# A change to a kernel

A Trainium2 kernel in Tile. Each change is traced through the code before it is run; then its result is given, and at the end why.

## The inputs

From the reference program:

~~~python
D_MODEL = 1024
BATCH = 1
SEQ = 2048
DEPTH = 1
HEAD_DIM = 64
FOX_HEADS = D_MODEL // (2 * HEAD_DIM)
FOX_WIDTH = FOX_HEADS * HEAD_DIM
MLA_HEADS = D_MODEL // (2 * HEAD_DIM)
MLA_NOPE_DIM = 64
MLA_ROPE_DIM = 32
MLA_QK_DIM = MLA_NOPE_DIM + MLA_ROPE_DIM
MLA_V_DIM = 64
MLA_WIDTH = MLA_HEADS * MLA_V_DIM
MIX_WIDTH = FOX_WIDTH + MLA_WIDTH
Q_LORA_RANK = 3 * D_MODEL // 8
KV_LORA_RANK = D_MODEL // 4
D_FF = 4 * D_MODEL
BLOCK_Q = 128
ROPE_THETA = 10000.0
EPS = 1e-6
OFF_FQ = 0
OFF_FK = OFF_FQ + FOX_WIDTH
OFF_FV = OFF_FK + FOX_WIDTH
OFF_FF = OFF_FV + FOX_WIDTH
OFF_CQ = OFF_FF + FOX_HEADS
OFF_CKV = OFF_CQ + Q_LORA_RANK
OFF_KR = OFF_CKV + KV_LORA_RANK
IN_COLS = OFF_KR + MLA_ROPE_DIM
kernel_name = "hymba_fox_mla_hybrid_block"
_drawn_inputs = setup_inputs
def setup_inputs(seed: int = 0) -> dict:
    key = jax.random.key(seed)
    ks = jax.random.split(key, 16)
    f32 = jnp.float32
    def w(k, shape, fan_in):
        return jax.random.normal(k, shape, f32) * (fan_in ** -0.5)
    def gain(k, shape):
        return 1.0 + 0.02 * jax.random.normal(k, shape, f32)
    x = jax.random.normal(ks[0], (BATCH, SEQ, D_MODEL), f32)
    offsets = jax.random.randint(ks[1], (BATCH, 1), 0, 64, dtype=jnp.int32)
    positions = jnp.arange(SEQ, dtype=jnp.int32)[None, :] + offsets
    return {
        "x": x,
        "positions": positions,
        "attn_norm_g": gain(ks[2], (DEPTH, D_MODEL)),
        "w_in": w(ks[3], (DEPTH, D_MODEL, IN_COLS), D_MODEL),
        "b_forget": 3.0 + 0.5 * jax.random.normal(ks[4], (DEPTH, FOX_HEADS), f32),
        "q_norm_g": gain(ks[5], (DEPTH, Q_LORA_RANK)),
        "w_uq": w(ks[6], (DEPTH, Q_LORA_RANK, MLA_HEADS * MLA_QK_DIM), Q_LORA_RANK),
        "kv_norm_g": gain(ks[7], (DEPTH, KV_LORA_RANK)),
        "w_ukv": w(ks[8], (DEPTH, KV_LORA_RANK, MLA_HEADS * (MLA_NOPE_DIM + MLA_V_DIM)), KV_LORA_RANK),
        "fox_out_g": gain(ks[9], (DEPTH, FOX_WIDTH)),
        "mla_out_g": gain(ks[10], (DEPTH, MLA_WIDTH)),
        "w_o": w(ks[11], (DEPTH, MIX_WIDTH, D_MODEL), MIX_WIDTH),
        "mlp_norm_g": gain(ks[12], (DEPTH, D_MODEL)),
        "w_up": w(ks[13], (DEPTH, D_MODEL, D_FF), D_MODEL),
        "w_down": w(ks[14], (DEPTH, D_FF, D_MODEL), D_FF),
        "final_norm_g": gain(ks[15], (D_MODEL,)),
    }
def setup_inputs(seed=0):
    import zlib
    import numpy as np
    out = dict(_drawn_inputs(seed))
    spreads = {}
    factors = {'q_norm_g': 4.874,
     'kv_norm_g': 3.222,
     'fox_out_g': 5.255,
     'mla_out_g': 5.031,
     'mlp_norm_g': 3.81,
     'final_norm_g': 2.856}
    for name, (base, spread) in spreads.items():
        noise = np.random.default_rng([zlib.crc32(name.encode()), seed]).standard_normal(out[name].shape)
        drawn = base * np.exp(spread * noise) if base else spread * noise
        out[name] = __import__('jax').numpy.asarray(drawn.astype(out[name].dtype))
    for name, factor in factors.items():
        out[name] = (out[name] * factor).astype(out[name].dtype)
    return out
~~~

## The kernel

This version passes the check below. Parts that the changes do not touch are left out, as marked.

~~~python
import math
from contextlib import ExitStack
import concourse.bass as bass
import concourse.tile as tile
from concourse import mybir
from concourse._compat import with_exitstack
F32 = mybir.dt.float32
F32R = mybir.dt.float32r
BF16 = mybir.dt.bfloat16
I32 = mybir.dt.int32
AF = mybir.ActivationFunctionType
ALU = mybir.AluOpType
AX = mybir.AxisListType
PSUM = bass.MemoryType.PSUM
DRAM = bass.MemoryType.DRAM
P = 128
D = 1024
S = 2048
NT = S // P
KD = D // P
HD = 64
H = 8
ROPE = 32
QKD = 96
RQ = 384
RKV = 256
FF = 4096
EPS = 1e-6
FC = 512
NC = FF // FC
OFF_FQ, OFF_FK, OFF_FV, OFF_FF, OFF_CQ, OFF_CKV, OFF_KR = 0, 512, 1024, 1536, 1544, 1928, 2184
IN_COLS = 2216
NEG = -1.0e30
TWO_PI_PARTS = (6.28125, 0.0019340515136718750, 1.255623e-06)
RND = 12582912.0
def f32v(ap):
    return ap.bitcast(F32)
@with_exitstack
def block_kernel(ctx, tc, x, positions, attn_norm_g, w_in, b_forget, q_norm_g, w_uq, kv_norm_g, w_ukv,
# ... lines 40 to 43 left out
    w_in, w_uq, w_ukv, w_o, w_up, w_down = (
        w.rearrange("o a b -> (o a) b") for w in (w_in, w_uq, w_ukv, w_o, w_up, w_down))
    cst = ctx.enter_context(tc.tile_pool(name="cst", bufs=1))
    sml = ctx.enter_context(tc.tile_pool(name="sml", bufs=4))
    drm = ctx.enter_context(tc.tile_pool(name="drm", bufs=1, space=DRAM))
    def scratch(name, shape):
        return drm.tile(shape, F32, name=name)
    ident = cst.tile([P, P], F32, name="ident")
    nc.sync.dma_start(ident, consts[:, 0:P])
    identb = cst.tile([P, P], BF16, name="identb")
    nc.vector.tensor_copy(identb, ident)
    maskb = cst.tile([P, P], BF16, name="maskb")
    mhalf = cst.tile([P, 16], F32, name="mhalf")
    nc.vector.memset(mhalf, -0.5)
    onecol = cst.tile([P, 1], F32, name="onecol")
    nc.vector.memset(onecol, 1.0)
    def bcast(pool, src, n, name):
        t = pool.tile([P, n], F32, name=name)
        nc.sync.dma_start(t, src.broadcast_to([P, n]))
        return t
    def rstd(ssq, n, w=1):
        v = sml.tile([P, 4], F32, name="rs_v")[:, 0:w]
        nc.vector.tensor_scalar(v, ssq, 1.0 / n, EPS, ALU.mult, ALU.add)
        y = sml.tile([P, 4], F32, name="rs_y")[:, 0:w]
        nc.gpsimd.tensor_tensor(y, v, mhalf[:, 0:w], ALU.pow)
        t = sml.tile([P, 4], F32, name="rs_t")[:, 0:w]
        nc.vector.tensor_tensor(t, y, y, ALU.mult)
        nc.vector.tensor_tensor(t, t, v, ALU.mult)
        nc.vector.tensor_scalar(t, t, -0.5, 1.5, ALU.mult, ALU.add)
        r = sml.tile([P, 4], F32, name="rs_r")[:, 0:w]
        nc.vector.tensor_tensor(r, y, t, ALU.mult)
        return r
    def split_ps(hi, lo, ps, scale=None):
        if scale is None:
            nc.scalar.activation(hi, ps, AF.Copy)
            nc.vector.tensor_tensor(lo, ps, f32v(hi), ALU.subtract)
        else:
            nc.scalar.activation(hi, ps, AF.Copy, scale=scale)
            nc.vector.scalar_tensor_tensor(lo, ps, scale, f32v(hi), ALU.mult, ALU.subtract)
    def split_w(hi, lo, raw, eng="pool"):
        if eng == "pool":
            nc.gpsimd.tensor_scalar(hi, raw, 1.0, 1.0, ALU.mult, ALU.mult)
        else:
            nc.scalar.activation(hi, raw, AF.Copy)
        nc.vector.tensor_tensor(lo, raw, f32v(hi), ALU.subtract)
    waiting = []
    WB = 3
    DEFER_X, DEFER_C = 2, 3
    def later(n, f):
        waiting.append([n, f])
    def flush(all_=True):
        while True:
            due = [w for w in waiting if all_ or w[0] <= 0]
            if not due:
                return
            waiting.remove(due[0])
            due[0][1]()
    def mm3(ps, lhs, rhs, nk):
        for k in range(nk):
            lh, ll = lhs(k)
            rh, rl = rhs(k)
            nc.tensor.matmul(ps, lh, rh, start=(k == 0), stop=False)
            nc.tensor.matmul(ps, lh, rl, start=False, stop=False)
            nc.tensor.matmul(ps, ll, rh, start=False, stop=(k == nk - 1))
        for w in waiting:
            w[0] -= 1
    def opd(w, sl=slice(None)):
        return lambda k: (w[0][:, k, sl], w[1][:, k, sl])
    def opd4(w, sl=slice(None)):
        return lambda k: (w[0][k // 4][:, k % 4, sl], w[1][k // 4][:, k % 4, sl])
    def tk(i):
        return slice(i * P, (i + 1) * P)
    fq = [scratch(f"fq{i}", [H, HD, S]) for i in range(2)]
# ... lines 117 to 129 left out
    class Slots:
        def __init__(self, name, n):
            self.name, self.free, self.held, self.pools = name, [], {}, []
            self.add(n)
        def add(self, n):
            n0 = len(self.pools)
            self.pools += [ctx.enter_context(tc.tile_pool(name=f"{self.name}{n0 + i}", bufs=1)) for i in range(n)]
            self.free += range(n0, n0 + n)
        def get(self, shape, dt=F32R):
            n = self.free.pop(0)
            t = self.pools[n].tile(shape, dt, name=f"{self.name}_{n}")
            self.held[id(t)] = t, n
            return t
        def put(self, *tiles):
            for t in tiles:
                self.free.append(self.held.pop(id(t))[1])
        def ring(self, shape, dt=F32R):
            t = self.get(shape, dt)
            self.put(t)
            return t
    s8 = Slots("big", 8)
    def load_parts(kind, h, tiles, parts):
        a, b, c, d, v = tiles
        ld = nc.sync.dma_start
# ... lines 154 to 171 left out
        if v is not None:
            load_v(kind, h, v, tt)
    def load_v(kind, h, v, tt):
        nc.sync.dma_start(f32v(v[:, tt]), (fv if kind == "fox" else mv).rearrange("(t p) h d -> h p t d", p=P)[h, :, tt])
    def load_decay(h, c, d):
        nc.gpsimd.memset(f32v(c[HD:HD + 2]), 1.0)
        nc.sync.dma_start(f32v(d[HD:HD + 2, :]).rearrange("i (t k) -> i t k", k=P),
                          fb.rearrange("i (t h) k -> h i t k", h=H)[h])
    def passes(kind, a, b, c, d):
        if kind == "fox":
            return [(a, b, P), (c, d, HD + 2)]
        return [(a, b, QKD), (a, d, QKD), (c, b, QKD)]
    with ExitStack() as es:
        pa = es.enter_context(tc.tile_pool(name="pa", bufs=1))
        pw = es.enter_context(tc.tile_pool(name="pw", bufs=2))
        pst = es.enter_context(tc.tile_pool(name="pst", bufs=2))
        ptp = es.enter_context(tc.tile_pool(name="ptp", bufs=2, space=PSUM))
        pmm = es.enter_context(tc.tile_pool(name="pmm", bufs=4, space=PSUM))
        cc = pa.tile([P, 3 * P + 16], F32, name="cc")
        nc.sync.dma_start(cc, consts[:, P:])
        cum_u = cc[:, 0:P]
        cum_x = cc[:, P:2 * P]
        inv_freq = cc[:, 3 * P:]
        nc.vector.tensor_copy(maskb, cc[:, 2 * P:3 * P])
        cos2 = pa.tile([P, NT, ROPE], F32, name="cos2")
        sinm = pa.tile([P, NT, ROPE], F32, name="sinm")
        krf = pa.tile([P, NT, 40], F32, name="krf")
        def rope_tables(pool):
            pos_i = pool.tile([P, NT], I32, name="pos_i")
            nc.sync.dma_start(pos_i, positions.rearrange("b (t p) -> p (b t)", p=P))
            pos = pool.tile([P, NT], F32, name="pos")
            nc.vector.tensor_copy(pos, pos_i)
            ang = pool.tile([P, NT, 16], F32, name="ang")
            nc.vector.tensor_tensor(ang, pos.unsqueeze(2).broadcast_to([P, NT, 16]),
                                    inv_freq.unsqueeze(1).broadcast_to([P, NT, 16]), ALU.mult)
            n = pool.tile([P, NT, 16], F32, name="rope_n")
            r = pool.tile([P, NT, 16], F32, name="rope_r")
            for quarter in (0, 1):
# ... lines 210 to 217 left out
                nc.vector.tensor_scalar(r, r, 3.1415925, -3.1415925, ALU.min, ALU.max)
                dst = cos2 if quarter else sinm
                nc.scalar.activation(dst[:, :, 16:32], r, AF.Sin)
                nc.vector.tensor_scalar(dst[:, :, 0:16], dst[:, :, 16:32], 1.0 if quarter else -1.0, None, ALU.mult)
        g_att = bcast(pa, attn_norm_g, D, "g_att")
        g_q = bcast(pa, q_norm_g, RQ, "g_q")
        g_kv = bcast(pa, kv_norm_g, RKV, "g_kv")
        b_f = bcast(pa, b_forget, H, "b_f")
        junk = pa.tile([P, D], F32, name="junk")
        def prep(g):
            hi, lo = ([s8.get([P, 4, 512]) for _ in range(2)] for _ in range(2))
            for i in range(4):
                t = 4 * g + i
                xt = pst.tile([P, D], F32, name="xt")
                nc.sync.dma_start(xt, x[t * P:(t + 1) * P, :])
                ssq = sml.tile([P, 1], F32, name="ssq")
                nc.scalar.activation(junk, xt, AF.Square, accum_out=ssq)
                r = rstd(ssq, D)
                nc.vector.scalar_tensor_tensor(xt, xt, r, g_att, ALU.mult, ALU.mult)
                def turn(i=i, xt=xt):
                    tp = ptp.tile([P, KD, P], F32, name="tp")
                    for k in range(KD):
                        nc.tensor.transpose(tp[:, k], xt[:, tk(k)], ident)
                    for n in range(2):
                        split_ps(hi[n][:, :, tk(i)], lo[n][:, :, tk(i)], tp[:, 4 * n:4 * n + 4])
                if g == 0:
                    turn()
                else:
                    later(DEFER_X * (i + 1), turn)
            return hi, lo
        def load_w(n, nk, src):
            parts = []
            step = max(1, 1024 // n)
            for p0 in range(0, nk, 4):
                p1 = min(nk, p0 + 4)
                hi = pw.tile([P, p1 - p0, n], F32R, name="w_hi", bufs=WB)
                lo = pw.tile([P, p1 - p0, n], F32R, name="w_lo", bufs=WB)
                parts.append((hi, lo))
                for k0 in range(p0, p1, step):
                    k1 = min(p1, k0 + step)
                    raw = pw.tile([P, k1 - k0, n], F32, name="w_raw", bufs=3)
# ... lines 259 to 267 left out
        def wop(w, sl=slice(None)):
            return lambda k: (w[k // 4][0][:, k % 4, sl], w[k // 4][1][:, k % 4, sl])
# ... lines 270 to 272 left out
        def load_in(*cols):
            def src(k0, k1):
                o, r = 0, []
                for c0, cn in cols:
                    r.append((o, win[:, k0:k1, c0:c0 + cn]))
                    o += cn
                return r
            return load_w(sum(c[1] for c in cols), KD, src)
        def to_cT(i, cn, nk, dst):
            tp = ptp.tile([P, nk, P], F32, name="tp")
            for k in range(nk):
                nc.tensor.transpose(tp[:, k], cn[:, k * P:(k + 1) * P], ident)
            split_ps(dst[0][:, :, tk(i)], dst[1][:, :, tk(i)], tp)
        def latents(g, hT):
            cq = [pa.tile([P, 3, 512], F32R, name=f"cq{i}") for i in range(2)]
            ck = [pa.tile([P, 2, 512], F32R, name=f"ck{i}") for i in range(2)]
            for w, n, nn, gg, dst in ((load_in((OFF_CQ, RQ)), RQ, RQ, g_q, cq),
                                      (load_in((OFF_CKV, 288), (OFF_FF, 8)), RKV, 296, g_kv, ck)):
                for i in range(4):
                    ps = pmm.tile([P, 512], F32, name="mm")
                    mm3(ps[:, 0:nn], opd4(hT, tk(i)), wop(w), KD)
                    ssq = sml.tile([P, 1], F32, name="ssq")
                    nc.scalar.activation(junk[:, 0:n], ps[:, 0:n], AF.Square, accum_out=ssq)
                    r = rstd(ssq, n)
                    cn = pst.tile([P, n], F32, name="cn", bufs=4)
# ... lines 298 to 303 left out
        def store_rows(ps, sc, dst, h0, g):
            sh = pst.tile([P, 512], F32R, name="st_hi", bufs=3)
            sl = pst.tile([P, 512], F32R, name="st_lo", bufs=3)
            split_ps(sh, sl, ps, sc)
            for s, dd in ((sh, dst[0]), (sl, dst[1])):
                nc.scalar.dma_start(dd[h0:h0 + 2, :, g * 512:(g + 1) * 512].rearrange("h d s -> (h d) s"), f32v(s))
        def store_v(ps, n, dst, t, h0):
            st = pst.tile([P, n, 2 * HD], F32R, name="st_v", bufs=3)
            split_ps(st[:, :, 0:HD], st[:, :, HD:2 * HD], ps.rearrange("p (h d) -> p h d", d=HD))
            nc.scalar.dma_start(dst[t * P:(t + 1) * P, h0:h0 + n, :], f32v(st))
        def fox_qk(g, hT, c):
            w = load_in((256 * c, 256))
            dst, sc = (fq, 0.125) if c < 2 else (fk, None)
            for m in range(2):
                ps = pmm.tile([P, 512], F32, name="mm")
                mm3(ps, wop(w, tk(m)), opd4(hT), KD)
                store_rows(ps, sc, dst, (4 * c + 2 * m) % H, g)
                flush(False)
        def fox_v(g, hT, c):
            w = load_in((OFF_FV + 256 * c, 256))
            for i in range(4):
                ps = pmm.tile([P, 512], F32, name="mm")
                mm3(ps[:, 0:256], opd4(hT, tk(i)), wop(w), KD)
                store_v(ps[:, 0:256], 4, fv, 4 * g + i, 4 * c)
                flush(False)
        def rotary_keys(g):
            ts4 = slice(4 * g, 4 * g + 4)
            kro = pst.tile([P, 4, ROPE], F32, name="kro", bufs=1)
            krt = pst.tile([P, 4, ROPE], F32, name="krt", bufs=1)
# ... lines 333 to 336 left out
            pk = ptp.tile([P, P], F32, name="tp")
            nc.tensor.transpose(pk, kro.rearrange("p t r -> p (t r)"), ident)
            kh = pst.tile([P, P], F32R, name="kh", bufs=1)
            kl = pst.tile([P, P], F32R, name="kl", bufs=1)
# ... lines 341 to 343 left out
        def forget_gates(pf):
            def tl(name, dt=F32):
                return pf.tile([P, P], dt, name=name)
# ... lines 347 to 366 left out
            pt = ptp.tile([P, 512], F32, name="tp")
# ... lines 368 to 370 left out
            pF = ptp.tile([P, 512], F32, name="tp")
# ... lines 372 to 378 left out
        def mla_rows(g, c, nk, src, dst, sc):
            w = load_w(512, nk, lambda k0, k1: [(0, src[:, k0:k1, :, 0:HD])])
            for m in range(4):
                ps = pmm.tile([P, 512], F32, name="mm")
                mm3(ps, wop(w, tk(m)), opd(c), nk)
                store_rows(ps, sc, dst, 2 * m, g)
                flush(False)
        def mla_v(g, ck):
            w = load_w(512, 2, lambda k0, k1: [(0, ukv[:, k0:k1, :, HD:2 * HD])])
            for i in range(4):
                ps = pmm.tile([P, 512], F32, name="mm")
                mm3(ps, opd(ck, tk(i)), wop(w), 2)
                store_v(ps, H, mv, 4 * g + i, 0)
                flush(False)
        def mla_qrope(g, cq):
            w = load_w(256, 3, lambda k0, k1: [(0, uq[:, k0:k1, :, HD:QKD])])
            pr = ptp.tile([P, 2, 512], F32, name="tp")
            for i in range(4):
                t = 4 * g + i
                ps = pmm.tile([P, 512], F32, name="mm")
                mm3(ps[:, 0:256], opd(cq, tk(i)), wop(w), 3)
                pq = ps[:, 0:256].rearrange("p (h r) -> p h r", r=ROPE)
                ro = pst.tile([P, H, ROPE], F32, name="ro", bufs=4)
                rt = pst.tile([P, H, ROPE], F32, name="rt")
                def tb(a):
                    return a.unsqueeze(1).broadcast_to([P, H, a.shape[-1]])
# ... lines 405 to 407 left out
                nc.gpsimd.tensor_tensor(ro, ro, rt, ALU.add)
                def turn(i=i, ro=ro):
                    for q in range(2):
                        nc.tensor.transpose(pr[:, q, tk(i)], ro[:, 4 * q:4 * q + 4].rearrange("p h r -> p (h r)"), ident)
                later(2, turn)
                flush(False)
            def store():
                for q in range(2):
                    sh = pst.tile([P, 512], F32R, name="st_hi", bufs=3)
                    sl = pst.tile([P, 512], F32R, name="st_lo", bufs=3)
                    split_ps(sh, sl, pr[:, q], mscale)
                    nc.scalar.dma_start(mr[0][q, :, g * 512:(g + 1) * 512], f32v(sh))
                    nc.scalar.dma_start(mr[1][q, :, g * 512:(g + 1) * 512], f32v(sl))
            later(2, store)
        hT = prep(0)
        with tc.tile_pool(name="prope", bufs=1) as prope:
            rope_tables(prope)
        for g in range(4):
# ... lines 426 to 436 left out
            if g == 3:
                with tc.tile_pool(name="pfg", bufs=1) as pf:
# ... lines 439 to 452 left out
    go = cst.tile([P, KD], F32, name="go")
    nc.sync.dma_start(go[:, 0:4], fox_out_g.rearrange("o (k p) -> p (o k)", p=P))
    nc.sync.dma_start(go[:, 4:8], mla_out_g.rearrange("o (k p) -> p (o k)", p=P))
    QB = 4
    s8.add(8)
    s4 = Slots("mid", 18)
    big = s8.ring
    def mid(shape, dt=F32):
        return s4.ring(shape, dt)
    with ExitStack() as es:
        sma = es.enter_context(tc.tile_pool(name="sma", bufs=4))
# ... lines 464 to 466 left out
        pss = es.enter_context(tc.tile_pool(name="pss", bufs=2, space=PSUM))
        pspt = es.enter_context(tc.tile_pool(name="pspt", bufs=4, space=PSUM))
        def load_head(kind, h):
            if (kind, h) == ("fox", 0):
                tiles = first
# ... lines 472 to 486 left out
        def cuts(t):
            n = t + 1
            nch = -(-n // 8)
            ends = [0]
            for c in range(nch):
                ends.append(ends[-1] + (n - ends[-1]) // (nch - c))
            return [(a * P, b * P) for a, b in zip(ends, ends[1:])]
        def score_steps(head, qb, st):
# ... lines 495 to 497 left out
            negm = sma.tile([P, QB, nch], F32, name=f"negm{nch}")
            lsum = sma.tile([P, QB, nch], F32, name=f"lsum{nch}")
            fac = sma.tile([P, QB, nch], F32, name=f"fac{nch}")
            steps = []
            def step(j, c):
                t = QB * qb + j
                k0, k1 = cuts(t)[c]
                w = k1 - k0
                prob = mid([P, 1024])
                st["p"][j].append((k0, prob))
                nb = 1 if w <= 512 else 2
                wb = w // nb
                ps = pss.tile([P, 2, 512], F32, name="ps_s")
                qs = slice(t * P, (t + 1) * P)
                wm = max(wb, 256)
                for i in range(nb):
                    kb = k0 + i * wb
                    for n, (l, r, rows) in enumerate(ops):
                        nc.tensor.matmul(ps[:, i, 0:wm], l[0:rows, qs], r[0:rows, kb:kb + wm], start=(n == 0),
                                         stop=(n == len(ops) - 1))
                        if n == 0 and kb + wb == (t + 1) * P:
                            nc.tensor.matmul(ps[:, i, wb - P:wb], identb, maskb, start=False, stop=False)
                src = ps[:, 0:nb, 0:wb]
                nc.vector.tensor_reduce(negm[:, j, c:c + 1], src, AX.XY, ALU.max, negate=True)
                nc.scalar.activation(prob[:, 0:w].rearrange("p (b w) -> p b w", b=nb), src, AF.Exp,
                                     bias=negm[:, j, c:c + 1], accum_out=lsum[:, j, c:c + 1])
                if c == nch - 1:
                    norm(j)
            def norm(j):
                rl = sma.tile([P, 1], F32, name="rl")
                if nch == 1:
                    nc.vector.reciprocal(rl, lsum[:, j])
                else:
                    m = sma.tile([P, 1], F32, name="mmin")
                    nc.vector.tensor_reduce(m, negm[:, j], AX.X, ALU.min)
                    nc.scalar.activation(fac[:, j], negm[:, j], AF.Exp, scale=-1.0, bias=m)
                    l2 = sma.tile([P, nch], F32, name=f"l2{nch}")
                    l1 = sma.tile([P, 1], F32, name="l1")
# ... lines 536 to 545 left out
        def value_steps(head, row0, qb, st):
# ... lines 547 to 550 left out
            def step(kt):
                j0 = max(0, kt - QB * qb)
                o0 = j0 * P
                ps = pspt.tile([P, 512], F32, name="ps_t")
                for j in range(j0, QB):
                    k0, prob = [p for p in st["p"][j] if p[0] <= kt * P][-1]
                    nc.tensor.transpose(ps[:, j * P:(j + 1) * P], prob[:, kt * P - k0:(kt + 1) * P - k0], ident)
                if len(due) == 3:
                    due[0]()
                n = turns[0] = (turns[0] + 1) % 3
                hi, lo = place[2 * n], place[2 * n + 1]
                split_ps(hi[:, o0:], lo[:, o0:], ps[:, o0:])
                parts[kt] = hi, lo, o0
                due.append(lambda: product(kt))
            def product(kt):
                if kt not in parts:
                    return
                due.pop(0)
                if kt == 0:
                    st["o"] = pspt.tile([P, 512], F32, name="ps_t")
                hi, lo, o0 = parts.pop(kt)
                nc.tensor.matmul(st["o"][:, o0:], v[:, kt, :], hi[:, o0:], start=(kt == 0), stop=False)
                nc.tensor.matmul(st["o"][:, o0:], v[:, kt, :], lo[:, o0:], start=False, stop=(kt == nk - 1))
                if kt == nk - 1:
                    o1 = f32v(place[6])
                    nc.scalar.activation(o1, st["o"], AF.Copy)
                    o2 = f32v(place[7][0:HD])
                    nc.sync.dma_start(o2, o1[HD:P])
                    nc.gpsimd.tensor_tensor(o2, o2, o1[0:HD], ALU.add)
                    nc.sync.dma_start(mixT[row0:row0 + HD, qb * 512:(qb + 1) * 512], o2)
            for kt in range(nk):
                steps.append((lambda kt=kt: step(kt), lambda kt=kt: product(kt)))
            return steps
        order = []
        for i in range(4 * H + 2):
            if i < 4 * H:
                order.append(("fox", i // 4, i % 4))
            if i >= 2:
                order.append(("mla", (i - 2) // 4, (i - 2) % 4))
        SLACK, BEHIND = 14, 9
        queue, heads, at, at_v = [], {}, 0, 0
        def add(when, f):
            queue.append((when, len(queue), f))
        for n, (kind, h, qb) in enumerate(order):
            unit = {}
            def start(kind=kind, h=h, qb=qb, unit=unit, n=n):
                if kind not in heads or heads[kind][0] != h:
                    heads[kind] = h, load_head(kind, h)
                row0 = (0 if kind == "fox" else 512) + h * HD
                unit["s"] = score_steps(heads[kind][1], qb, unit)
                unit["v"] = value_steps(heads[kind][1], row0, qb, unit)
            add(at, start)
            nch = qb // 2 + 1
            b = at
            for j in range(QB):
                for c in range(nch):
                    add(b, lambda i=j * nch + c, u=unit: u["s"][i]())
                    b += (QB * qb + j + 1) / nch
            at += sum(QB * qb + j + 1 for j in range(QB))
            b = max(at + SLACK, at_v)
            for kt in range(QB * qb + QB):
                add(b, lambda i=kt, u=unit: u["v"][i][0]())
                add(b + BEHIND, lambda i=kt, u=unit: u["v"][i][1]())
                b += min(QB, QB * qb + QB - kt)
            at_v = b
        for _, _, f in sorted(queue, key=lambda q: q[:2]):
            f()
        for t, sl in zip(room, (s8, s4, s4)):
            sl.put(t)
    ORDER = [("A11", "B11"), ("A12", "B21"), ("S1", "T1"), ("S2", "T2"), ("A22", "T4"), ("S3", "T3"), ("S4", "B22")]
    pz = ctx.enter_context(tc.tile_pool(name="pz", bufs=1))
    COMB = {"S1": ("A21", "A22", ALU.add, "A22"), "S3": ("A11", "A21", ALU.subtract, "A21"),
            "S2": ("S1", "A11", ALU.subtract, "A11"), "S4": ("A12", "S2", ALU.subtract, "A12"),
            "T1": ("B12", "B11", ALU.subtract, "B11"), "T3": ("B22", "B12", ALU.subtract, "B12"),
            "T2": ("B22", "T1", ALU.subtract, "B22"), "T4": ("B21", "T2", ALU.subtract, "B21")}
    ssq2 = pz.tile([P, NT], F32, name="ssq2")
    pc = ctx.enter_context(tc.tile_pool(name="pc", bufs=4, space=PSUM))
    def bank2():
        return pc.tile([P, 2, 512], F32, name="mm")
    def split(slots, shape, raw, eng=None):
        hi, lo = slots.get(shape), slots.get(shape)
        split_to(hi, lo, raw, eng)
        return hi, lo
    def split_to(hi, lo, raw, eng=None):
        nc.scalar.activation(hi, raw, AF.Copy)
        (eng or nc.vector).tensor_tensor(lo, raw, f32v(hi), ALU.subtract)
    def combine(raws, q, eng=None):
        a, b, op, place = COMB[q]
        (eng or nc.gpsimd).tensor_tensor(raws[place], raws[a], raws[b], op)
        raws[q] = raws.pop(place)
    wo = []
    for k2 in range(KD // 2):
        wh, wl = s8.get([P, 2, D]), s8.get([P, 2, D])
        for k in (2 * k2, 2 * k2 + 1):
            raw = mid([P, D])
            nc.sync.dma_start(raw, w_o[k * P:(k + 1) * P, :])
            nc.gpsimd.tensor_scalar(wh[:, k % 2], raw, go[:, k:k + 1], 1.0, ALU.mult, ALU.mult)
            nc.vector.scalar_tensor_tensor(wl[:, k % 2], raw, go[:, k:k + 1], f32v(wh[:, k % 2]), ALU.mult, ALU.subtract)
        wo.append((wh, wl))
    g_m = pz.tile([P, D], F32, name="g_m")
    nc.sync.dma_start(g_m, mlp_norm_g.broadcast_to([P, D]))
    def fetch(t, first):
        mt = s4.get([P, KD, P], F32)
        nc.sync.dma_start(mt, mixT.rearrange("(k p) s -> p k s", p=P)[:, :, tk(t)])
        sq = s4.get([P, KD, P], F32)
        nc.scalar.activation(sq, mt, AF.Square)
        nc.gpsimd.tensor_tensor(sq[:, 0::2], sq[:, 0::2], sq[:, 1::2], ALU.add)
        nc.gpsimd.tensor_tensor(sq[:, 0::4], sq[:, 0::4], sq[:, 2::4], ALU.add)
        mh, ml = s4.get([P, KD, P]), s4.get([P, KD, P])
        nc.scalar.activation(mh, mt, AF.Copy)
        nc.vector.tensor_tensor(ml, mt, f32v(mh), ALU.subtract)
        s4.put(mt)
        st = [mh, ml]
        def stats():
            pr = bank2()
            for g in range(2):
                nc.tensor.matmul(pr[:, 0, g:g + 1], sq[:, 4 * g], onecol, start=True, stop=True)
            s4.put(sq)
            st.append(rstd(pr[:, 0, 0:2], 512, 2))
        later(0 if first else 3, stats)
        return st
    TS, PLAINS = ("T1", "T3", "T2", "T4"), ("B11", "B21", "B22")
    UNITS = TS + tuple((q, i) for q in PLAINS for i in range(2))
    xraw = [{q: s8.get([P, 4, 512], F32) for q in TS}, {}]
    xs = [{"B11": [s8.get([P, 4, 512]) for _ in range(2)]}, {}]
    def turn(b, j, ha, hb):
        ta, tb = bank2(), bank2()
        for h, tp in ((hb, tb), (ha, ta)):
            for k in range(KD):
                nc.tensor.transpose(tp[:, k // 4, tk(k % 4)], h[:, tk(k)], ident)
        s4.put(ha, hb)
        b11, b21, b12, b22 = ta[:, 0], ta[:, 1], tb[:, 0], tb[:, 1]
        kept = []
        def pair(u, dt):
            t = s4.ring([P, 2, 512], dt)
            kept.append((u, t))
            return [t[:, 0], t[:, 1]]
        if b == 0:
            t1, t3, t2, t4 = (xraw[0][q][:, j] for q in TS)
            p11 = [t[:, j] for t in xs[0]["B11"]]
        else:
            (t1, t3), (t2, t4) = pair(0, F32), pair(2, F32)
            p11 = pair(4, F32R)
        p21, p22 = pair(6, F32R), pair(8, F32R)
        tt = nc.vector.tensor_tensor
        nc.scalar.activation(t3, b12, AF.Copy)
        for p_, q in ((p22, b22), (p11, b11), (p21, b21)):
            nc.scalar.activation(p_[0], q, AF.Copy)
        tt(t1, t3, b11, ALU.subtract)
        tt(t3, b22, t3, ALU.subtract)
        tt(t2, b22, t1, ALU.subtract)
        tt(t4, b21, t2, ALU.subtract)
        for p_, q in ((p22, b22), (p11, b11), (p21, b21)):
            tt(p_[1], q, f32v(p_[0]), ALU.subtract)
        for u, t in kept:
            nc.scalar.dma_start(xd[b, u:u + 2, :, j].rearrange("q p c -> p q c"), f32v(t))
    def x_load(b, *qs):
        for q in qs:
            if q in TS:
                xraw[b][q] = t = s8.get([P, 4, 512], F32)
                nc.sync.dma_start(t, xd[b, UNITS.index(q)])
            else:
                xs[b][q] = [s8.get([P, 4, 512]) for _ in range(2)]
                for i, t in enumerate(xs[b][q]):
                    nc.sync.dma_start(f32v(t), xd[b, UNITS.index((q, i))])
    def x_split(b, *qs):
        for q in qs:
            t = xraw[b].pop(q)
            xs[b][q] = split(s8, [P, 4, 512], t)
            s8.put(t)
    wraw, wu = [{} for _ in range(2 * NC)], [{} for _ in range(2 * NC)]
    def up_load(s):
        c = s % NC
        for q in ("A11", "A22", "A21", "A12"):
            i, j = int(q[1]) - 1, int(q[2]) - 1
            wraw[s][q] = t = s4.get([P, 4, 256], F32)
            nc.sync.dma_start(t, w_up[j * 512:(j + 1) * 512, c * FC + 256 * i:c * FC + 256 * (i + 1)]
                              .rearrange("(k p) f -> p k f", p=P))
    def up_prep(s, step):
        raws = wraw[s]
        q = ("A11", "A22", "A12", "S1", "S2", "S3", "S4")[step]
        wu[s][q] = split(s4, [P, 4, 256], raws[q])
        if step == 1:
            combine(raws, "S1")
            combine(raws, "S3")
        elif step == 2:
            combine(raws, "S2")
        elif step == 3:
            combine(raws, "S4")
        if step > 2:
            s4.put(raws.pop(q))
# ... lines 742 to 744 left out
    hold = None
    for n, t in enumerate(seq):
# ... lines 747 to 750 left out
        xt = s4.get([P, D], F32)
        nc.sync.dma_start(xt, x[tk(t), :])
        for g in range(2):
            ps = bank2()
            for half in range(2):
                hs = slice(half * 512, (half + 1) * 512)
                mm3(ps[:, half], lambda k: (mh[:, 4 * g + k], ml[:, 4 * g + k]),
                    lambda k: (wo[2 * g + k // 2][0][:, k % 2, hs], wo[2 * g + k // 2][1][:, k % 2, hs]), 4)
                flush(False)
            nc.vector.scalar_tensor_tensor(xt, ps.rearrange("p h d -> p (h d)"), r2[:, g:g + 1], xt, ALU.mult, ALU.add)
        s4.put(mh, ml)
        hn = s4.get([P, D], F32)
        nc.scalar.activation(hn, xt, AF.Square, accum_out=ssq2[:, t:t + 1])
        nc.scalar.dma_start(x2d[tk(t), :], xt)
        nc.vector.scalar_tensor_tensor(hn, xt, rstd(ssq2[:, t:t + 1], D), g_m, ALU.mult, ALU.mult)
        s4.put(xt)
        if n % 2:
            later(3, lambda b=t // 8, j=t % 4, ha=hold, hb=hn: turn(b, j, ha, hb))
        hold = hn
        if n == 11:
            x_load(0, "B21")
        if n == 13:
            up_load(0)
        if n == 15:
            up_prep(0, 0)
            up_prep(0, 1)
    for w in wo:
        s8.put(*w)
    up_prep(0, 2)
    x_split(0, "T1")
    up_prep(0, 3)
    x_split(0, "T2")
    G_AT = {"A11": 0, "A21": 1, "A12": 2, "A22": 3}
    draw, dn, held = ([{} for _ in range(2 * NC)] for _ in range(3))
    def down_load(s, *qs):
        b, c = divmod(s, NC)
        for q in qs:
            draw[s][q] = t = s4.get([P, 2, 512], F32)
            if q[0] == "A":
                nc.sync.dma_start(t, gd[b, c, G_AT[q]])
            else:
                i, j = int(q[1]) - 1, int(q[2]) - 1
                nc.sync.dma_start(t, w_down[c * FC + 256 * i:c * FC + 256 * (i + 1), 512 * j:512 * (j + 1)]
                                  .rearrange("(k p) d -> p k d", p=P))
    def plain(s):
        return s == 2 * NC - 1
    PLAIN = [("A11", "B11"), ("A22", "B22"), ("A12", "B21"), ("A21", "B12")]
    def index(s, q):
        return next(i for i, o in enumerate(PLAIN if plain(s) else ORDER) if q in o)
# ... lines 800 to 815 left out
    def down_free_raw(s, *qs):
        for q in qs:
            s4.put(draw[s].pop(q))
    def down_free(s, i):
        s8.put(*held[s].pop(i))
        for q in ORDER[i]:
            if (q, "slot") in dn[s]:
                s4.put(dn[s].pop((q, "slot")))
    def down_start(s):
        down_load(s, "A11", "B11", "A22", "B22")
        if s:
            down_load(s, "A21", "B12")
    def down_prep(s, step):
        r = draw[s]
        if plain(s):
            if step == 2:
                down_load(s, "A12", "B21")
            if step in (0, 1, 3, 4):
                qs = PLAIN[(0, 1, None, 2, 3)[step]]
                down_split(s, *qs)
                down_free_raw(s, *qs)
        elif step == 0:
            if not s:
                down_load(s, "A21", "B12")
            down_split(s, "A11", "B11")
            combine(r, "T1")
        elif step == 1:
            down_split(s, "A22", "B22")
            for q in ("S1", "T3", "S3", "T2"):
                combine(r, q)
        elif step == 2:
            down_load(s, "A12", "B21")
            combine(r, "S2")
        elif step == 3:
            down_split(s, "A12", "B21")
            combine(r, "S4")
            combine(r, "T4")
        else:
            qs = (("S1", "T1"), ("S2", "T2"), ("S3", "T3"), ("T4", "S4"))[step - 4]
            down_split(s, *qs)
            down_free_raw(s, *qs)
    LO_POOL = ("S3", "T2", "S4")
    macc = {}
    junk = pz.tile([P, 512], BF16, name="junk2")
    def rows(d, b, half, right):
        r0 = 1024 * b + 512 * half
        return d[r0:r0 + 512, 512 * right:512 * right + 512].rearrange("(j p) d -> p j d", p=P)
    def m_init(b, n):
        i, half, right = ((1, 0, 0), (4, 1, 0), (6, 0, 1))[n]
        macc[b, i] = t = s8.get([P, 4, 512], F32)
        nc.sync.dma_start(t, rows(x2d, b, half, right))
    def out_store(b, c, q, t):
        nc.scalar.dma_start(gd[b, c, q], t)
    def x_next(i):
        if i == 0:
            x_load(1, "B11")
        elif i == 1:
            x_load(1, "B21")
        elif i == 2:
            x_load(1, "T1", "T2")
        elif i == 3:
            x_split(1, "T1")
        elif i == 4:
            x_split(1, "T2")
            x_load(1, "T4")
        elif i == 5:
            x_load(1, "T3")
            x_split(1, "T4")
        else:
            x_split(1, "T3")
            x_load(1, "B22")
    uv = cc2 = None
    pend = []
    for s in range(2 * NC):
# ... lines 890 to 895 left out
        for i, (qa, qb) in enumerate(ORDER):
            wh, wl = wu[s].pop(qa)
            xh, xl = xs[b][qb]
            ps = bank2()
            for m in range(2):
                mm3(ps[:, m], lambda k: (wh[:, k, tk(m)], wl[:, k, tk(m)]),
                    lambda k: (xh[:, :, tk(k)], xl[:, :, tk(k)]), 4)
            flush(False)
            s4.put(wh, wl)
            if s == 0 and i == 0:
                x_split(0, "T4")
            if s == 0 and i == 1:
                flush()
                up_prep(0, 4)
                x_split(0, "T3")
                x_load(0, "B22")
                up_prep(0, 5)
                up_prep(0, 6)
                up_load(1)
            if uv is None:
                uv = s8.get([P, 2, 2, 512], F32)
                cc2 = s8.get([P, 2, 2, 512], F32)
            u, v = uv[:, 0], uv[:, 1]
            while pend:
                pend.pop()()
            def result(q, a, n):
                g = cc2[:, n]
                nc.vector.tensor_tensor(g, a, ps, ALU.add)
                nc.vector.scalar_tensor_tensor(g, g, 0.0, g, ALU.max, ALU.mult)
                pend.append(lambda b=b, c=c: out_store(b, c, q, g))
# ... lines 926 to 932 left out
            elif i == 3:
                add(u, u, ps, ALU.add)
                add(v, u, hold5, ALU.add)
            elif i == 4:
                add(u, u, ps, ALU.add)
            elif i == 5:
                result(3, v, 0)
                result(2, u, 1)
            else:
                result(1, v, 0)
            if c == NC - 1:
                s8.put(xh, xl)
                if b == 0:
                    x_next(i)
            if s + 1 < 2 * NC:
                if s or i > 1:
                    up_prep(s + 1, i)
                elif i:
                    up_prep(1, 0)
                    up_prep(1, 1)
            else:
                down_prep(0, i)
                if i >= 3 and i < 6:
                    m_init(0, i - 3)
    while pend:
        pend.pop()()
    s8.put(uv, cc2)
    g_f = pz.tile([P, D], F32, name="g_m")
    nc.sync.dma_start(g_f, final_norm_g.rearrange("(o d) -> o d", o=1).broadcast_to([P, D]))
    def fin_a(b, half, j, cl, cr):
        ss = sml.tile([P, 2], F32, name="fin_ss")
        nc.scalar.activation(junk, cl[:, j], AF.Square, accum_out=ss[:, 0:1])
        nc.scalar.activation(junk, cr[:, j], AF.Square, accum_out=ss[:, 1:2])
        return ss
    def fin_b(b, half, j, cl, cr, ss):
        nc.vector.tensor_tensor(ss[:, 0:1], ss[:, 0:1], ss[:, 1:2], ALU.add)
        r = rstd(ss[:, 0:1], D)
        r0 = 1024 * b + 512 * half + P * j
        for side, t in ((0, cl), (1, cr)):
            nc.vector.scalar_tensor_tensor(t[:, j], t[:, j], r, g_f[:, 512 * side:512 * side + 512], ALU.mult, ALU.mult)
            nc.scalar.dma_start(out[r0:r0 + P, 512 * side:512 * side + 512], t[:, j])
        if j == 3:
            s8.put(cl, cr)
    def tadd(a, b_, eng=None):
        (eng or nc.vector).tensor_tensor(a, a, b_, ALU.add)
    pool = nc.gpsimd
    plan = {}
    def when(at, f):
        plan.setdefault(at, []).append(f)
    def finish_rows(half, j, at):
        rs = slice(512 * half + P * j, 512 * half + P * (j + 1))
        t, r = [], []
        def load():
            t.append(s4.get([P, 1024], F32))
            nc.sync.dma_start(t[0], y0[rs, :])
        def squares():
            ss = sml.tile([P, 2], F32, name="fin_ss")
            for h in range(2):
                nc.scalar.activation(junk, t[0][:, 512 * h:512 * (h + 1)], AF.Square, accum_out=ss[:, h:h + 1])
            r.append(ss)
        def scale():
            ss, = r
            nc.vector.tensor_tensor(ss[:, 0:1], ss[:, 0:1], ss[:, 1:2], ALU.add)
            nc.vector.scalar_tensor_tensor(t[0], t[0], rstd(ss[:, 0:1], D), g_f, ALU.mult, ALU.mult)
        def store():
            nc.sync.dma_start(out[rs, :], t[0])
            s4.put(t[0])
        for n, f in zip((0, 1, 2, 2.5), (load, squares, scale, store)):
            when(at + n, f)
    def set_aside(half, right, n):
        nc.sync.dma_start(rows(y0, 0, half, right), macc[0, n])
        s8.put(macc[0, n])
    for n in range(8):
        finish_rows(n // 4, n % 4, 7 * (NC + 1 + n * 3 // 4) + 4)
    for s in range(2 * NC):
# ... lines 1008 to 1010 left out
        if plain(s):
            m = [macc[b, n] for n in range(7)]
            fins = []
            for n in range(8):
                j, half = divmod(n, 2)
                cl, cr = (m[4], m[5]) if half else (m[1], m[6])
                ps = bank2()
                for side in range(2):
                    def at(q, k):
                        return [t[:, k % 2] for t in dn[s][q]]
                    mm3(ps[:, side], lambda k: [t[:, tk(j)] for t in at(f"A{half + 1}{k // 2 + 1}", k)],
                        lambda k: at(f"B{k // 2 + 1}{side + 1}", k), 4)
                tadd(cl[:, j], ps[:, 0])
                tadd(cr[:, j], ps[:, 1])
                if fins:
                    fin_b(*fins.pop())
                w = b, half, j, cl, cr
                fins.append((*w, fin_a(*w)))
            fin_b(*fins.pop())
            continue
        for i, (qa, qb) in enumerate(ORDER):
            (gh, gl), (wh, wl) = dn[s][qa], dn[s][qb]
            if (b, i) not in macc:
                macc[b, i] = s8.get([P, 4, 512], F32)
            m = [macc.get((b, n)) for n in range(7)]
            for jj in range(2):
                ps = bank2()
# ... lines 1038 to 1087 left out
_INS = ['x', 'positions', 'attn_norm_g', 'w_in', 'b_forget', 'q_norm_g', 'w_uq', 'kv_norm_g', 'w_ukv',
        'fox_out_g', 'mla_out_g', 'w_o', 'mlp_norm_g', 'w_up', 'w_down', 'final_norm_g']
def shape_constants():
    import numpy as np
    c = np.zeros((P, 4 * P + 16), np.float32)
    i = np.arange(P)
    c[:, 0:P] = np.eye(P)
    c[:, P:2 * P] = i[:, None] <= i[None, :]
    c[:, 2 * P:3 * P] = (i[:, None] % H == i[None, :] % H) & (i[:, None] < i[None, :])
    c[:, 3 * P:4 * P] = np.where(i[None, :] > i[:, None], NEG, 0.0)
    c[:, 4 * P:] = np.float32(10000.0) ** (-np.arange(0, ROPE, 2, dtype=np.float32) / np.float32(ROPE))
    return c
def kernel(**inputs):
    import numpy as np
    import concourse.bacc as bacc
    from concourse.bass_utils import run_bass_kernel_spmd
    nc = bacc.Bacc("TRN2", target_bir_lowering=False, num_devices=1)
# ... lines 1105 to 1107 left out
    for name, a in host.items():
        arrays[f"in_{name}"] = a
        args.append(nc.dram_tensor(f"in_{name}", a.shape, mybir.dt.from_np(a.dtype), kind="ExternalInput").ap())
    args.append(nc.dram_tensor("out_0", (1, S, D), F32, kind="ExternalOutput").ap())
    with tile.TileContext(nc) as tc:
        block_kernel(tc, *args)
    r = run_bass_kernel_spmd(nc, [arrays], core_ids=[0])
    return r.results[0]["out_0"]
~~~

## The check

Each version is built for the chip and then run in the instruction-level simulator with its race detector on. The run must end, and the outputs must be finite and agree with the reference within bounds. A version can fail by a data race, a semaphore race, a deadlock, NaN or inf, wrong values, a read of memory that it has not written, or a refusal by the build. The simulator fills memory that was never written with NaN and refuses most reads of bytes that still belong to an earlier tile. Tile gives a tile its slot at its first write; tiles of one tag take their slots in the order in which the code first writes them, while other ready work may be reordered; a deadlock over slots is found when the kernel is built.

## Change 1, to the kernel above

~~~diff
--- before.py
+++ after.py
@@ -187,6 +187,12 @@
         pst = es.enter_context(tc.tile_pool(name="pst", bufs=2))
         ptp = es.enter_context(tc.tile_pool(name="ptp", bufs=2, space=PSUM))
         pmm = es.enter_context(tc.tile_pool(name="pmm", bufs=4, space=PSUM))
+        def load_x(t):
+            xt = pst.tile([P, D], F32, name="xt")
+            nc.sync.dma_start(xt, x[t * P:(t + 1) * P, :])
+            return xt
+        xts = [load_x(0)]
+        g_att = bcast(pa, attn_norm_g, D, "g_att")
         cc = pa.tile([P, 3 * P + 16], F32, name="cc")
         nc.sync.dma_start(cc, consts[:, P:])
         cum_u = cc[:, 0:P]
@@ -219,7 +225,6 @@
                 dst = cos2 if quarter else sinm
                 nc.scalar.activation(dst[:, :, 16:32], r, AF.Sin)
                 nc.vector.tensor_scalar(dst[:, :, 0:16], dst[:, :, 16:32], 1.0 if quarter else -1.0, None, ALU.mult)
-        g_att = bcast(pa, attn_norm_g, D, "g_att")
         g_q = bcast(pa, q_norm_g, RQ, "g_q")
         g_kv = bcast(pa, kv_norm_g, RKV, "g_kv")
         b_f = bcast(pa, b_forget, H, "b_f")
@@ -228,8 +233,7 @@
             hi, lo = ([s8.get([P, 4, 512]) for _ in range(2)] for _ in range(2))
             for i in range(4):
                 t = 4 * g + i
-                xt = pst.tile([P, D], F32, name="xt")
-                nc.sync.dma_start(xt, x[t * P:(t + 1) * P, :])
+                xt = xts.pop() if xts else load_x(t)
                 ssq = sml.tile([P, 1], F32, name="ssq")
                 nc.scalar.activation(junk, xt, AF.Square, accum_out=ssq)
                 r = rstd(ssq, D)
@@ -581,14 +585,25 @@
             for kt in range(nk):
                 steps.append((lambda kt=kt: step(kt), lambda kt=kt: product(kt)))
             return steps
+        def prepare_wo(half):
+            raw = s8.get([P, 2, D], F32)
+            for k2 in (2 * half, 2 * half + 1):
+                nc.sync.dma_start(raw, w_o[2 * k2 * P:(2 * k2 + 2) * P, :].rearrange("(k p) d -> p k d", p=P))
+                wh, wl = s8.get([P, 2, D]), s8.get([P, 2, D])
+                for k in range(2):
+                    g = go[:, 2 * k2 + k:2 * k2 + k + 1]
+                    nc.gpsimd.tensor_scalar(wh[:, k], raw[:, k], g, 1.0, ALU.mult, ALU.mult)
+                    nc.gpsimd.scalar_tensor_tensor(wl[:, k], raw[:, k], g, f32v(wh[:, k]), ALU.mult, ALU.subtract)
+                wo.append((wh, wl))
+            s8.put(raw)
         order = []
         for i in range(4 * H + 2):
             if i < 4 * H:
                 order.append(("fox", i // 4, i % 4))
             if i >= 2:
                 order.append(("mla", (i - 2) // 4, (i - 2) % 4))
-        SLACK, BEHIND = 14, 9
-        queue, heads, at, at_v = [], {}, 0, 0
+        SLACK, BEHIND = 14, 2
+        queue, heads, wo, at, at_v = [], {}, [], 0, 0
         def add(when, f):
             queue.append((when, len(queue), f))
         for n, (kind, h, qb) in enumerate(order):
@@ -613,6 +628,10 @@
                 add(b + BEHIND, lambda i=kt, u=unit: u["v"][i][1]())
                 b += min(QB, QB * qb + QB - kt)
             at_v = b
+            if (kind, qb) == ("fox", 3) and h == H - 1:
+                add(b + 9, lambda: prepare_wo(1))
+            if (kind, qb) == ("mla", 1) and h == H - 1:
+                add(at, lambda: prepare_wo(0))
         for _, _, f in sorted(queue, key=lambda q: q[:2]):
             f()
         for t, sl in zip(room, (s8, s4, s4)):
@@ -638,15 +657,6 @@
         a, b, op, place = COMB[q]
         (eng or nc.gpsimd).tensor_tensor(raws[place], raws[a], raws[b], op)
         raws[q] = raws.pop(place)
-    wo = []
-    for k2 in range(KD // 2):
-        wh, wl = s8.get([P, 2, D]), s8.get([P, 2, D])
-        for k in (2 * k2, 2 * k2 + 1):
-            raw = mid([P, D])
-            nc.sync.dma_start(raw, w_o[k * P:(k + 1) * P, :])
-            nc.gpsimd.tensor_scalar(wh[:, k % 2], raw, go[:, k:k + 1], 1.0, ALU.mult, ALU.mult)
-            nc.vector.scalar_tensor_tensor(wl[:, k % 2], raw, go[:, k:k + 1], f32v(wh[:, k % 2]), ALU.mult, ALU.subtract)
-        wo.append((wh, wl))
     g_m = pz.tile([P, D], F32, name="g_m")
     nc.sync.dma_start(g_m, mlp_norm_g.broadcast_to([P, D]))
     def fetch(t, first):
@@ -765,7 +775,7 @@
         nc.vector.scalar_tensor_tensor(hn, xt, rstd(ssq2[:, t:t + 1], D), g_m, ALU.mult, ALU.mult)
         s4.put(xt)
         if n % 2:
-            later(3, lambda b=t // 8, j=t % 4, ha=hold, hb=hn: turn(b, j, ha, hb))
+            later(3 if n < 15 else 5, lambda b=t // 8, j=t % 4, ha=hold, hb=hn: turn(b, j, ha, hb))
         hold = hn
         if n == 11:
             x_load(0, "B21")
@@ -905,8 +915,9 @@
             if s == 0 and i == 0:
                 x_split(0, "T4")
             if s == 0 and i == 1:
+                up_prep(0, 4)
+            if s == 0 and i == 2:
                 flush()
-                up_prep(0, 4)
                 x_split(0, "T3")
                 x_load(0, "B22")
                 up_prep(0, 5)
@@ -945,11 +956,11 @@
                 if b == 0:
                     x_next(i)
             if s + 1 < 2 * NC:
-                if s or i > 1:
+                if s or i > 2:
                     up_prep(s + 1, i)
-                elif i:
-                    up_prep(1, 0)
-                    up_prep(1, 1)
+                elif i == 2:
+                    for n in range(3):
+                        up_prep(1, n)
             else:
                 down_prep(0, i)
                 if i >= 3 and i < 6:
@@ -1109,7 +1120,7 @@
         arrays[f"in_{name}"] = a
         args.append(nc.dram_tensor(f"in_{name}", a.shape, mybir.dt.from_np(a.dtype), kind="ExternalInput").ap())
     args.append(nc.dram_tensor("out_0", (1, S, D), F32, kind="ExternalOutput").ap())
-    with tile.TileContext(nc) as tc:
+    with tile.TileContext(nc, schedule_with_timeline_sim=True) as tc:
         block_kernel(tc, *args)
     r = run_bass_kernel_spmd(nc, [arrays], core_ids=[0])
     return r.results[0]["out_0"]
~~~

### Trace

1. Hunks in order.
   - `load_x`, `xts`, `g_att` move up: tag `xt` (2 bufs), pool `pa`.
   - The old `g_att` line goes, and `prep` pops `xts` first.
   - `prepare_wo` is added: `s8` slots, sync DMA from `w_o`, and two Pool ops per k.
   - `BEHIND` goes from 9 to 2, and `wo` becomes a list made in the attention block.
   - Two `add` calls place `prepare_wo(1)` and `prepare_wo(0)`.
   - The old `wo` loop goes, with its four `mid` raws in turn.
   - The `later` count for n = 15 goes from 3 to 5.
   - The s = 0 preparation is split over i = 1 and i = 2.
   - The `up_prep(1, ..)` calls move to i = 2.
   - `schedule_with_timeline_sim=True` is passed.

2. Early load. Can a wrong x tile reach `prep`? `xts = [load_x(0)]` holds one tile. At g = 0, i = 0, t = 0 the pop returns it; every later trip finds `xts` empty and calls `load_x(t)`. The name is `xt` in both places, so the tag still has two buffers and the same first-write order. `g_att` is written by `bcast` before `prep(0)` reads it, and `bcast` is defined earlier. Closed.

3. Times in the attention queue. A unit of block qb has 16·qb + 10 score steps (10, 26, 42, 58), and its value spacing sums to the same: for qb = 3, thirteen 4s plus 3, 2, 1 is 58. With `b = max(at + SLACK, at_v)`, the value work of a unit ends at its own `at` + 72 once a 58 unit has gone by. Hand run: fox(0,3) gives at 146, values 160 to 218; mla(0,1) gives at 172, values 218 to 244 = 172 + 72.

4. Which `prepare_wo` runs first? The order near the end is fox(7,3), mla(7,1), mla(7,2), mla(7,3). Let F be `at` after fox(7,3). Half 1 is queued at F + 72 + 9 = F + 81. Half 0 is queued at `at` after mla(7,1), F + 26. Half 0 therefore runs first, and `wo` becomes k2 = 0, 1, 2, 3, as `wo[2 * g + k // 2]` expects. All scores end at F + 126, so both run within the queue.

5. Do the five `s8.get` calls take slots of a head still in use? `room` returns one `s8` tile, so 15 slots circulate through `big = s8.ring`. `load_parts` unpacks five tiles a head; `load_head` is partly left out, and the count rests on that unpacking. Fifteen slots are then the last three heads: mla6, fox7, mla7, oldest first.
   - Half 0 pops the five of mla6. With A the `at` after mla(6,3), its values end at A + 72, last product at A + 73; half 0 comes at A + 42 + 10 + 58 + 26 = A + 136.
   - Half 0 puts `raw` at the back. Half 1 pops the five of fox7, whose last product is at F + 73, before F + 81.
   - mla7 keeps its five slots to the end.
   
   Every access of the old tiles is emitted before the new tile, so the slot wait can be met.

6. `raw` is one tile loaded twice per half. The second DMA overwrites bytes that `tensor_scalar` and `scalar_tensor_tensor` read for the first k2. Tile tracks this write-after-read, across Pool and the DMA. Size is 2·1024·4 = 8 KiB, equal to the `[P, 4, 512]` slot. The DMA puts row 2·k2·128 + k·128 + p at `raw[p, k]`, and g is column 2·k2 + k of `go`: the old mapping.

7. Is the new Pool op legal? `nc.gpsimd.scalar_tensor_tensor` has only SBUF operands (`wl`, `raw`, `go`, `wh`), so the PSUM ban does not apply. The Trainium skill does not say whether Pool accepts this two-op form; the kernel used it only on Vector. Nothing printed refuses it. This remains a risk, not a finding.

8. `BEHIND` = 2. Three `place` pairs rotate. With spacing 4, `product(kt)` precedes `step(kt + 1)`. In the tail, product 14 ties in time with step 15, and the lower queue index puts the product first. Product 15 comes at end + 1, the next unit's step 0 at end and its product 0 at end + 2. So `st["o"]` of the next unit begins after the previous evacuation is emitted, and at most two pairs are outstanding. `start=(kt == 0)` still comes first. `ps_t` has four slots: one for `o`, three for steps. Closed.

9. `s8` after attention: 8 for `wo`, 8 free once `room` returns. `xraw[0]` takes 4, B11 takes 2, B21 at n = 11 takes 2: 16 of 16, as before. Removing the `mid` raws only shortens use of `s4`.

10. The deferred `turn`. Count 5 falls to 3 after s = 0, i = 0 (two `mm3`), to 1 after i = 1, to -1 after i = 2, where `flush(False)` runs it. `x_split(0, "T1")` already precedes the s loop, so this last pair must belong to b = 1; its rows in `xd` are read by `x_load(1, ..)` only at c = NC - 1. Not needed earlier.

11. Does `s4` (18) overflow with `ha`, `hb` held longer?
    - Before the loop: `ha`, `hb` 2, raws S2, S3, S4 3, split pairs A11, A22, A12, S1 8: 13.
    - i = 0 puts A11: 11. i = 1 puts A12: 9; `up_prep(0, 4)` adds 2 and puts 1: 10.
    - i = 2: `turn` puts 2, giving 8, and rings five of ten free slots; S1 put: 6. `up_prep(0, 5)` and `(0, 6)` give 8; `up_load(1)` gives 12; `up_prep(1, 0..2)` adds 6: 18.
    - i = 3 puts 2 and preps: 17; i = 6 ends at 14, and four raws of the next load make 18.
    
    It reaches the limit exactly and never pops an empty list.

12. `s8` in the same stretch: xraw 4, B11 and B21 4, T1 and T2 splits bring 10, T4 11, `uv` and `cc2` 13, T3 14, B22 16. It fits.

13. Are operands ready? S2 is split at i = 1 for i = 3. S3 with T3 is ready for i = 5, and S4 with B22 for i = 6. `up_prep(1, 2)` now runs in i = 2, after the `up_load(1)` there; `(1, 3)` follows at i = 3 by `i > 2`. PSUM: `bank2` has four two-bank slots; at i = 2 `ps`, `ta`, `tb` need three, and older ones have emitted readers.

14. The scheduling flag is a builder option; how it reorders work is not visible, but dependencies and slot order remain Tile's. Riskiest new access: the write of half 1 into fox7's slots, closed by `add(b + 9, ..)` against the last product at b + 1. No fault was found; the residue is the Pool op and the flag. Forecast: a pass.

Verdict before the run: it passes the check (chance of passing: 80 in 100).

### Result

The version was refused by the build.

~~~text
ValueError: I-16561: Engine Pool is invalid for TensorScalarPtr instruction. Must be DVE. A scalar_tensor_tensor runs only on the Vector engine (DVE), and the compiler refuses the program. Use nc.vector.scalar_tensor_tensor
  line 1124, in kernel: block_kernel(tc, *args)
  line 636, in block_kernel: f()
  line 634, in <lambda>: add(at, lambda: prepare_wo(0))
  line 596, in prepare_wo: nc.gpsimd.scalar_tensor_tensor(wl[:, k], raw[:, k], g, f32v(wh[:, k]), ALU.mult, ALU.subtract)
~~~

## Trying a fix

Step 7 named this risk. The message's Pool `TensorScalarPtr` is the added `nc.gpsimd.scalar_tensor_tensor(wl[:, k], ...)`, first reached through `prepare_wo(0)`, before any run. The same line serves `prepare_wo(1)`; no other printed line repeats it. The residual must move to Vector, as in the removed loop; `tensor_scalar` may stay.

~~~diff
--- before.py
+++ after.py
@@ -594,5 +594,5 @@
                     g = go[:, 2 * k2 + k:2 * k2 + k + 1]
                     nc.gpsimd.tensor_scalar(wh[:, k], raw[:, k], g, 1.0, ALU.mult, ALU.mult)
-                    nc.gpsimd.scalar_tensor_tensor(wl[:, k], raw[:, k], g, f32v(wh[:, k]), ALU.mult, ALU.subtract)
+                    nc.vector.scalar_tensor_tensor(wl[:, k], raw[:, k], g, f32v(wh[:, k]), ALU.mult, ALU.subtract)
                 wo.append((wh, wl))
             s8.put(raw)
~~~

The Vector form with these operand types passed in the old `wo` loop, and both halves keep their places in the queue. No tile or slot is added. The new Vector reads of `raw` and `wh` cross from the DMA and Pool, which Tile orders. What remains is a second fault hidden by the refusal: the slot turnover in `s8`, the exact 18 in `s4`, or the scheduling flag. The recount finds none, so a pass is likely. Chance of passing: 86 in 100.

The patched version passed the check.

The patched version passed, so nothing behind the refusal fails the check: the slot turnover in `s8`, the count of 18 in `s4` and the scheduling flag all hold in it. It was not run on a chip. The patch cures the fault for the check and adds no order beyond the operands' own. It gives up one part of the change: the low halves of `w_o` go back to Vector. The try's "must move to Vector" is too strict: only the `scalar_tensor_tensor` has to be there, and the same residual could be formed on Pool from a `tensor_scalar` and a `tensor_tensor`. No other printed line needs mending.

## Why change 1 failed

The added `nc.gpsimd.scalar_tensor_tensor` asks Pool for an instruction that is accepted only on the Vector engine. That rule comes from the build's message, which names the instruction `TensorScalarPtr`. The operands play no part: all four are in SBUF, so the ban on Pool access to PSUM is not the reason. Before the change, the removed `wo` loop formed `wl` on `nc.vector`, and that choice of engine protected it.

On a chip. The build refuses this version, so no program exists and nothing reaches a chip.

The trace in hindsight. Step 7 reached the exact line and went wrong. It wrote "Nothing printed refuses it. This remains a risk, not a finding", and step 14 turned that into a forecast of a pass. It cleared only the place of the operands and left open whether the operation exists on Pool.

The code gave a strong sign. Every printed `scalar_tensor_tensor` of the kernel before the change is on `nc.vector`, and the removed `wo` loop put `wh` on Pool and `wl` on Vector, for the same tensors. The printed Pool compute uses `tensor_scalar`, `tensor_tensor` and `memset`.

Step 7's phrase "two-op form" also misses the difference: Pool's `tensor_scalar` already takes `ALU.mult, ALU.mult`. What is new is a scalar operand together with a second tensor.

Step 4's order, half 0 before half 1, agrees with the traceback. The slot counts of steps 5, 9, 11 and 12 recount from the printed lines, and the patched version passed with the same slots. Step 5 still rests on five tiles a head, where `load_head` is partly left out; the pass does not prove that number.

Two smaller statements of the trace are false, without effect on the verdict. Step 1 speaks of four `mid` raws, but the removed loop calls `mid` eight times, twice for each of four k2. Step 3 calls 16·qb + 10 the number of score steps; it is the queue time that a unit adds to `at`, while the score steps number 4·nch, which is 4, 4, 8 and 8.

To carry over. When a change moves an operation to another engine, check that the operation itself exists there, apart from where its operands lie. `scalar_tensor_tensor` is accepted only on the Vector engine, so it has to stay there, or, for a residual like this one (`mult`, then `subtract`), on Pool be written as `tensor_scalar` and `tensor_tensor`.
